# A change to a kernel

A Trainium2 kernel in raw Bass. Each change is traced through the code before it is run; then its result is given, and at the end why.

## The inputs

From the reference program:

~~~python
D_MODEL = 1024
BATCH = 1
SEQ = 512
DEPTH = 1
D_HEAD = 64
NSA_HEADS = 8
NSA_KV_HEADS = 2
NSA_GROUP = NSA_HEADS // NSA_KV_HEADS
D_NSA = NSA_HEADS * D_HEAD
D_KV = NSA_KV_HEADS * D_HEAD
N_BRANCH = 3
N_GATES = NSA_HEADS * N_BRANCH
CMP_BLOCK = 32
CMP_STRIDE = 16
CMP_HIDDEN = 256
SEL_BLOCK = 64
SEL_TOPK = 16
WINDOW = 512
Q_BLOCK = 64
GMLP_GROUPS = 8
GMLP_GROUP_DIM = 64
D_GMLP = GMLP_GROUPS * GMLP_GROUP_DIM
CHUNK = 128
D_MIX = D_NSA + D_GMLP
D_PROJ = D_NSA + 6 * D_KV + N_GATES + 2 * D_GMLP
SPLITS = (D_NSA, D_NSA + D_KV, D_NSA + 2 * D_KV, D_NSA + 3 * D_KV, D_NSA + 4 * D_KV, D_NSA + 5 * D_KV, D_NSA + 6 * D_KV, D_NSA + 6 * D_KV + N_GATES)
REL_BUCKETS = 32
REL_MAX_DIST = 128
D_FF = 2816
CONV_WIDTH = 3
EPS = 1e-6
NEG_INF = -1e30
FORCED_SCORE = 1e4
_first_inputs = first_inputs
_narrow_inputs = first_inputs
DEPTH_2 = 2
CHUNK_2 = 64
Q_BLOCK_2 = 128
ROPE_THETA = 10000.0
RMS_EPS = 1e-6
A_HEADS = D_MODEL // 128
A_HEAD_DIM = 64
IDX_HEADS = 8
def setup_inputs(seed=0):
    out = dict(first_inputs(seed))
    for name, value in second_inputs(seed + 1).items():
        if name != "x":
            out[name + "_2"] = value
    for name, value in third_inputs(seed + 2).items():
        if name != "x":
            out[name + "_3"] = value
    return out
def setup_inputs(seed=0):
    import zlib
    import numpy as np
    out = dict(_drawn_inputs(seed))
    spreads = {}
    factors = {'cmp_b1_k': 3.767, 'k_norm_cmp': 2.838}
    for name, (base, spread) in spreads.items():
        noise = np.random.default_rng([zlib.crc32(name.encode()), seed]).standard_normal(out[name].shape)
        drawn = base * np.exp(spread * noise) if base else spread * noise
        out[name] = jnp.asarray(drawn.astype(out[name].dtype))
    for name, factor in factors.items():
        out[name] = (out[name] * factor).astype(out[name].dtype)
    return out
~~~

## The kernel

This version passes the check below. Parts that the changes do not touch are left out, as marked.

~~~python
import math
from contextlib import ExitStack, contextmanager
import numpy as np
import concourse.bass as bass
from concourse import mybir
from concourse.alu_op_type import AluOpType as ALU
F32 = mybir.dt.float32
ACT = mybir.ActivationFunctionType
AX_X = mybir.AxisListType.X
P = 128
T = 512
TT = T // P
# ... lines 13 to 23 left out
UNIT = 2048
# ... lines 25 to 45 left out
        self.psum = nc.alloc_psum_tensor("psum", [P, BANKS, BANK], F32)
# ... lines 47 to 101 left out
    def __init__(self, engine, sem, base=0):
        self.engine, self.sem, self.base, self.n = engine, sem, base, 0
# ... lines 104 to 113 left out
    engine.nop(nofuse=True)
# ... lines 115 to 122 left out
def round_unit(core, act, sems, c, half, per, a=1, n=UNIT):
    loaded, rounded, used = sems[0:2], sems[2:4], sems[6:8]
    act.wait_ge(loaded[half], 16 * c + 16)
    act.wait_ge(used[half], per * c + 1)
    hi = core.w_hi[:, half, :].rearrange("p (a b) -> p a b", a=a)[:, :, 0:n]
    core.nc.scalar.activation(hi, core.raw(half, a)[:, :, 0:n], ACT.Copy).then_inc(rounded[half], 1)
def rest_unit(core, dve, sems, c, half, a=1, n=UNIT):
    rounded, split = sems[2:4], sems[4:6]
    dve.wait_ge(rounded[half], c + 1)
    hi, lo = (w[:, half, :].rearrange("p (a b) -> p a b", a=a)[:, :, 0:n] for w in (core.w_hi, core.w_lo))
    core.nc.vector.tensor_tensor(lo, core.raw(half, a)[:, :, 0:n], hi.bitcast(F32), ALU.subtract
                                 ).then_inc(split[half], 1)
def load_following(core, sp, sems, following, done):
    for half, (a, src) in enumerate(following or ()):
# ... lines 137 to 141 left out
        a, src = following[0]
# ... lines 143 to 145 left out
        a, src = following[0]
# ... lines 147 to 155 left out
        starts.update(loaded0=16, loaded1=16)
    if prepared == SPLIT:
        starts.update(rounded0=1, split0=2)
# ... lines 159 to 166 left out
def walk(engine, n, visit, ahead=None, first=None):
# ... lines 168 to 183 left out
    nc.tensor.matmul(bank, l_hi, r_hi, start=start, stop=False)
    nc.tensor.matmul(bank, l_hi, r_lo, start=False, stop=False)
    return nc.tensor.matmul(bank, l_lo, r_hi, start=False, stop=stop)
def seen(core, half, a, k, lo, hi):
    b = UNIT // a
    return [w[:, half, k * b + lo:k * b + hi] for w in (core.w_hi, core.w_lo)]
DH = 64
LAYERS_2 = 2
A_HEADS, IDX_HEADS, IDX_DIM, B_HEADS = 8, 8, 32, 4
# ... lines 193 to 207 left out
class Ring:
    SEMS = ("loaded0", "loaded1", "rounded0", "rounded1", "split0", "split1", "used0", "used1")
    STARTS = {"split0": 1, "split1": 1, "used0": 1, "used1": 1}
    def __init__(self, core, sems, ready=0, turn=0):
        self.core = core
        self.loaded, self.rounded, self.split, self.used = sems[0:2], sems[2:4], sems[4:6], sems[6:8]
# ... lines 214 to 216 left out
class Units:
    def __init__(self, ring, counts, uses):
        self.ring, self.core = ring, ring.core
# ... lines 220 to 231 left out
    def round(self, act, c, half, per, a=1, n=UNIT):
# ... lines 233 to 235 left out
        hi = self.core.w_hi[:, s, :].rearrange("p (a b) -> p a b", a=a)[:, :, 0:n]
        self.core.nc.scalar.activation(hi, self.core.raw(s, a)[:, :, 0:n], ACT.Copy).then_inc(r.rounded[s], 1)
    def rest(self, dve, c, half, a=1, n=UNIT):
        s, r = self.slots[half], self.ring
        dve.wait_ge(r.rounded[s], self.at[half] + c + 1)
        hi, lo = (w[:, s, :].rearrange("p (a b) -> p a b", a=a)[:, :, 0:n] for w in (self.core.w_hi, self.core.w_lo))
        self.core.nc.vector.tensor_tensor(lo, self.core.raw(s, a)[:, :, 0:n], hi.bitcast(F32), ALU.subtract
# ... lines 243 to 250 left out
    def seen(self, half, a, k, lo, hi):
        return seen(self.core, self.slots[half], a, k, lo, hi)
    def used(self, ins, half):
        ins.then_inc(self.ring.used[self.slots[half]], 1)
class Rows:
# ... lines 256 to 258 left out
    def __init__(self, ring, src, tiles, weight, sems, source_ready=None, banks_free=None, order=FIRST, paired=False):
        self.core, self.src, self.weight, self.order = ring.core, src, weight, order
# ... lines 261 to 287 left out
        core, units = self.core, self.units
# ... lines 289 to 303 left out
        core, units = self.core, self.units
# ... lines 305 to 321 left out
    def split_source(self, act, c, half):
# ... lines 323 to 327 left out
        self.core.nc.scalar.activation(self.core.s_hi[:, s, :, :], self.src[:, bass.ds(4 * c + 2 * half, 2), :], ACT.Copy
# ... lines 329 to 372 left out
class Turn:
    SEMS = ("turned", "stored_act", "stored_dve")
    def __init__(self, core, jobs, others, ident, sems):
        self.core, self.jobs, self.ident, self.others = core, list(others) + list(jobs), ident, len(others)
# ... lines 377 to 406 left out
    def on_scalar(self, act, soon):
        for n in range(0, len(self.jobs), 2):
            if (n < self.soon) == soon:
                dst, src, scale = self.views(act, n)
                self.core.nc.scalar.activation(dst, src, ACT.Copy, scale=scale).then_inc(self.stored_act, 1)
# ... lines 412 to 419 left out
        self.core, self.rows, self.merged, self.gate, self.factor, self.loads = core, rows, merged, gate, factor, loads
# ... lines 421 to 459 left out
class FirstUnit:
    SEMS = ("first_loaded", "first_rounded")
    PIECES = 4
    def __init__(self, core, slot, units, free_after, round_at, rest_at):
        self.core, self.slot, self.units, self.free_after = core, slot, units, free_after
        self.round_at, self.rest_at = round_at, rest_at
    def take(self, sems):
        self.loaded, self.rounded = sems
# ... lines 468 to 474 left out
    def piece(self, i):
        lo, hi = i * UNIT // self.PIECES, (i + 1) * UNIT // self.PIECES
        return (self.core.raw(self.slot, 1)[:, 0, lo:hi], self.core.w_hi[:, self.slot, lo:hi],
                self.core.w_lo[:, self.slot, lo:hi])
    def on_scalar(self, act, n):
        if n in self.round_at:
            i = self.round_at.index(n)
            raw, hi, lo = self.piece(i)
            if i == 0:
                act.wait_ge(self.loaded, 16 * len(self.units))
            self.core.nc.scalar.activation(hi, raw, ACT.Copy).then_inc(self.rounded, 1)
    def on_vector(self, dve, n):
        if n in self.rest_at:
            i = self.rest_at.index(n)
            raw, hi, lo = self.piece(i)
            dve.wait_ge(self.rounded, i + 1)
            self.core.nc.vector.tensor_tensor(lo, raw, hi.bitcast(F32), ALU.subtract)
class Norm:
    SEMS = ("residual", "gained", "rested", "squared", "summed", "sum_ready", "mean_ready", "root_ready", "inverted")
    def __init__(self, core, ones, rows, gain, by_token, sems):
        self.core, self.ones, self.rows, self.gain, self.by_token = core, ones, rows, gain, by_token is not None
# ... lines 496 to 504 left out
    def gain_up(self, act, k):
        act.wait_ge(self.residual, k + 1)
        self.core.nc.scalar.activation(self.core.h_hi[:, k, :], self.core.x[:, k, :], ACT.Copy,
# ... lines 508 to 569 left out
        self.core, self.norm, self.weights, self.hidden = ring.core, norm, (gate_w, up_w), hidden
# ... lines 571 to 584 left out
        core = self.core
# ... lines 586 to 720 left out
class Seven(Gated):
    PLAIN = 3
    SEMS = Gated.SEMS + ("in_11", "in_12_0", "in_12_1", "in_21_0", "in_21_1", "in_22_0", "in_22_1", "normed", "sums", "half_used",
                         "sum_rounded", "sum_split", "combined", "rounded", "split", "multiplied", "kept", "gate_added",
# ... lines 725 to 731 left out
    def __init__(self, ring, norm, gate_w, up_w, hidden, conv, sems):
# ... lines 733 to 735 left out
        (self.normed, self.sums, self.half_used, self.sum_rounded, self.sum_split, self.combined, self.rounded, self.split,
         self.multiplied, self.kept, self.gate_added, self.up_added, self.high_added, self.low_silus, self.high_silus
         ) = sems[plain + 7:]
        core, K, H = self.core, self.HALF_K, self.HALF_T
# ... lines 740 to 784 left out
        gate, up, both = self.banks(q)
# ... lines 786 to 869 left out
        core, K, H = self.core, self.HALF_K, self.HALF_T
# ... lines 871 to 894 left out
    def round_block(self, act, n):
# ... lines 896 to 909 left out
        self.core.nc.scalar.activation(self.slot_view(self.core.w_hi, n), self.raw_of(n), ACT.Copy).then_inc(self.rounded, 1)
# ... lines 911 to 914 left out
    def rest_block(self, dve, n):
        dve.wait_ge(self.rounded, n + 1)
        hi, lo = self.slot_view(self.core.w_hi, n), self.slot_view(self.core.w_lo, n)
        self.core.nc.vector.tensor_tensor(lo, self.raw_of(n), hi.bitcast(F32), ALU.subtract).then_inc(self.split, 1)
# ... lines 919 to 940 left out
    def round_tokens(self, act, i):
        raw, (hi, lo) = self.token_splits()[i]
# ... lines 943 to 947 left out
        self.core.nc.scalar.activation(hi, raw, ACT.Copy).then_inc(self.sum_rounded, 1)
    def rest_tokens(self, dve, i):
        raw, (hi, lo) = self.token_splits()[i]
        dve.wait_ge(self.sum_rounded, i + 1)
        self.core.nc.vector.tensor_tensor(lo, raw, hi.bitcast(F32), ALU.subtract).then_inc(self.sum_split, 1)
# ... lines 953 to 969 left out
    def keep(self, act, q, j):
# ... lines 971 to 976 left out
        self.core.nc.scalar.activation(to, self.tiles(self.bank_of(self.PRODUCTS * q + j)), ACT.Copy, scale=-1.0 if negative else 1.0
# ... lines 978 to 1118 left out
class Tokens:
    SEMS = ("stored",)
    def __init__(self, ring, norm, weight, dst, sems):
        self.core, self.norm, self.weight, self.dst = ring.core, norm, weight, dst
# ... lines 1123 to 1133 left out
        core, n = self.core, CHUNKS_2[c][1]
# ... lines 1135 to 1176 left out
    def store(self, act, c, m):
# ... lines 1178 to 1181 left out
        to, bank = self.dst[:, m, at:at + n], self.bank(c, m)
# ... lines 1183 to 1186 left out
        self.core.nc.scalar.activation(to, bank, ACT.Copy, scale=self.norm.stat[:, m:m + 1]).then_inc(self.stored, 1)
# ... lines 1188 to 1213 left out
class Select:
    SEMS = ("flipped", "rounded", "rested", "doubled", "dotted", "relued", "weighed", "scaled", "masked", "picked", "dve_steps", "pool_steps")
# ... lines 1216 to 1222 left out
    def __init__(self, core, picker, pr, stored, rope, chunk_mask, ident, sems):
        self.core, self.picker, self.pr, self.stored, self.rope = core, picker, pr, stored, rope
        self.chunk_mask, self.ident = chunk_mask, ident
        (self.flipped, self.rounded, self.rested, self.doubled, self.dotted, self.relued, self.weighed, self.scaled, self.masked, self.picked,
# ... lines 1227 to 1235 left out
    def parts(self, n):
        hi, twice, lo = (self.qT[IDX_DIM * r:IDX_DIM * (r + 1), n, :] for r in range(3))
        return (hi, twice, lo) if n < IDX_HEADS else (hi, lo, twice)
# ... lines 1239 to 1250 left out
        core, nc = self.core, self.core.nc
# ... lines 1252 to 1273 left out
    def on_scalar(self, act, s, m):
        core, nc = self.core, self.core.nc
        for g, n in self.heads_at(s, m):
            act.wait_ge(self.flipped, g + 1)
            nc.scalar.activation(self.parts(n)[0], self.turned(g, n), ACT.Copy).then_inc(self.rounded, 1)
# ... lines 1279 to 1285 left out
    def on_vector(self, dve, s):
# ... lines 1287 to 1295 left out
        for m in range(4):
            for g, n in self.heads_at(s, m):
                hi, twice, lo = self.parts(n)
                dve.wait_ge(self.rounded, self.place(n) + 1)
                nc.vector.tensor_tensor(lo, self.turned(g, n), hi.bitcast(F32), ALU.subtract).then_inc(self.rested, 1)
# ... lines 1301 to 1320 left out
    def on_pool(self, pool):
        for n in sorted(range(IDX_HEADS + 1), key=self.place):
            hi, twice, lo = self.parts(n)
            pool.wait_ge(self.rounded, self.place(n) + 1)
            self.core.nc.gpsimd.tensor_copy(twice, hi).then_inc(self.doubled, 1)
# ... lines 1326 to 1331 left out
class Final:
# ... lines 1333 to 1336 left out
        self.core, self.ident, self.ones, self.rows, self.gain, self.out = core, ident, ones, rows, gain, out
# ... lines 1338 to 1392 left out
    def squares(self, act):
# ... lines 1394 to 1401 left out
        for n in self.BY_ACT:
            t = self.jobs[n][0]
            act.wait_ge(self.turned, n + 1)
            nc.scalar.activation(self.part(self.y, n), self.bank(n), ACT.Copy, scale=self.stat[:, 2, t:t + 1]
# ... lines 1406 to 1427 left out
def dense_chain(core, ones, src, out_w, gain, gate, up, down, conv=None, after=None, final=None, prepared=LOADED, turn=None, gated_sum=None,
                spans=None):
# ... lines 1430 to 1445 left out
    starts.update(ring_loaded0=16, ring_loaded1=0 if prepared == FIRST_SPLIT else 16, ring_rounded0=int(prepared >= SPLIT))
    if gated_sum:
        starts.update(ring_split0=2)
# ... lines 1449 to 1553 left out
def flip(core, jobs, ident, following=None, loaded=False, writes=()):
    nc = core.nc
    with stage(nc, "turned", "stored_act", "stored_dve", "written", *UNIT_SEMS,
# ... lines 1557 to 1588 left out
        def _(act):
            if loaded:
                round_following(core, act, sems, following, 0, 1)
            store(act, 0, lambda to, what, scale: nc.scalar.activation(to, what, ACT.Copy, scale=scale))
# ... lines 1593 to 1728 left out
def attend_layer(core, scratch_at, ident, pr, q_at, k_at, q_split, k_hi, k_lo, v_of, bias_of, out_of, width, scale, dve_from,
# ... lines 1730 to 1769 left out
        src = split_bank(j)[j % 2 * DH:(j % 2 + 1) * DH]
# ... lines 1771 to 1773 left out
    begun_starts = dict(split_turned=early // 2, rounded=early, rested=early, doubled_act=1, doubled_dve=1, copied1=32)
    with stage(nc, "split_turned", "rounded", "rested", "scored", "biased", "exp_done", "turned", "stored_act", "stored_dve",
               "weighed", "inverted", "out_done", "doubled_act", "doubled_dve", "copied0", "copied1", *(first.SEMS if first else ()), *beside.SEMS,
               starts={**beside.STARTS, **(begun_starts if begun else {})}) as (
            block, split_turned, rounded, rested, scored, biased, exp_done, turned, stored_act, stored_dve,
# ... lines 1779 to 1797 left out
        def _(sp):
            for u in range(2 if begun else 1, units + (2 if follow else 0)):
# ... lines 1800 to 1805 left out
                for ready, k in ((rounded, k_hi), (rested, k_lo)):
# ... lines 1807 to 1830 left out
                if n < steps:
                    u, t, nk = n // TT, tile(n), keys(n)
                    if n % TT == 0:
                        pe.wait_ge(rested, split_of(u, True) + 1)
                        if u:
                            pe.wait_ge(copied[u % 2], 32 * ((u + 1) // 2))
                        else:
                            pe.wait_ge(doubled_act, 1)
                            pe.wait_ge(doubled_dve, 1)
                    if n >= DEPTH:
                        pe.wait_ge(biased, n - DEPTH + 1)
                    q = q_split[:, spot(u), t * P:(t + 1) * P]
                    nc.tensor.matmul(core.bank(n % DEPTH)[:, 0:nk], q, k_hi[:, spot(u), 0:nk], start=True, stop=False)
                    nc.tensor.matmul(core.bank(n % DEPTH)[:, 0:nk], q, k_lo[:, spot(u), 0:nk], start=False, stop=True
                                     ).then_inc(scored, 1)
                if lag <= n < steps + lag:
                    s = n - lag
                    pe.wait_ge(exp_done, s + 1)
                    if s >= 2:
                        stored(pe, s - 2)
                    for k in range(0, keys(s), P):
                        mm = nc.tensor.transpose(core.bank(3 + s % 2)[:, k:k + P], pb[:, s % DEPTH, k:k + P], ident)
                    mm.then_inc(turned, 1)
                if n >= lag + 2:
                    s = n - lag - 2
                    u, t, g = s // TT, tile(s), s // per_bank
                    at = t % per_bank * stride
                    stored(pe, s)
                    if s == 0:
                        beside.wait_ones(pe)
                        pe.wait_ge(rested, early)
                    if g >= 2:
                        pe.wait_ge(out_done, g - 1)
                    for c in range(t + 1):
                        mm = nc.tensor.matmul(core.bank(6 + g % 2)[:, at:at + columns],
                                              pt[:, s % DEPTH, c * P:(c + 1) * P], v_of(u, c, columns),
                                              start=(c == 0), stop=(c == t))
                    mm.then_inc(weighed, 1)
                if split_after(n) and split_after(n) % 2 == 0:
                    split_two(split_after(n))
        @block.vector
        def _(dve):
            def rest(j):
                src, hi, lo = parts(j)
                dve.wait_ge(rounded, place(j) + 1)
                if j % (2 * units) == 0:
                    nc.vector.tensor_tensor(k_lo[DH:P, spot(unit_of(j)), :], src, hi.bitcast(F32), ALU.subtract).then_inc(doubled_dve, 1)
                nc.vector.tensor_tensor(lo, src, hi.bitcast(F32), ALU.subtract).then_inc(rested, 1)
            def finish(g):
                bank = core.bank(6 + g % 2).rearrange("p (t w) -> p t w", t=per_bank)
                f = factors[:, g % 2, 0:per_bank].unsqueeze(2)
                dve.wait_ge(weighed, per_bank * (g + 1))
                nc.vector.reciprocal(f, bank[:, :, width:width + 1]).then_inc(inverted, 1)
                dve.wait_ge(inverted, g + 1)
                nc.vector.tensor_tensor(out_of(g ^ 1 if width > DH else g), bank[:, :, 0:width], f.broadcast_to([P, per_bank, width]), ALU.mult
                                        ).then_inc(out_done, 1)
            for j in () if begun else first_order:
                rest(j)
            for n in range(steps + lag + 3):
                if n < steps:
                    u, t, nk = n // TT, tile(n), keys(n)
                    dve.wait_ge(scored, n + 1)
                    if n == 0:
                        beside.wait_bias(dve)
                    if n >= DEPTH:
                        dve.wait_ge(exp_done, n - DEPTH + 1)
                    nc.vector.tensor_tensor_reduce(sb[:, n % DEPTH, 0:nk], core.bank(n % DEPTH)[:, 0:nk], bias_of(u, t, nk),
                                                   -scale, -PICKED, ALU.add, ALU.min, stats[:, n % 4, :]
                                                   ).then_inc(biased, 1)
                    beside.on_vector(dve, n)
                    if first:
                        first.on_vector(dve, n)
                if n and split_after(n - 1):
                    rest(split_after(n - 1))
                if lag <= n < steps + lag and by_dve(n - lag):
                    store(dve, n - lag, nc.vector.tensor_copy).then_inc(stored_dve, 1)
                if n >= lag + 3 and (n - lag - 3) % per_bank == per_bank - 1:
                    finish((n - lag - 3) // per_bank)
        @block.scalar
        def _(act):
# ... lines 1911 to 1919 stand in the diff
                if n >= lag and not by_dve(n - lag):
                    store(act, n - lag, nc.scalar.copy).then_inc(stored_act, 1)
                if n < steps:
                    nk = keys(n)
                    act.wait_ge(biased, n + 1)
                    if n >= DEPTH:
                        act.wait_ge(turned, n - DEPTH + 1)
                    nc.scalar.activation(pb[:, n % DEPTH, 0:nk], sb[:, n % DEPTH, 0:nk], ACT.Exp, scale=-1.0,
                                         bias=stats[:, n % 4, :]).then_inc(exp_done, 1)
                    beside.on_scalar(act, n)
                    if first:
                        first.on_scalar(act, n)
                if split_after(n):
                    rounding(split_after(n))
def column_parts(core, rows_at, groups):
    loads, jobs = [], []
    for entries, dst in groups:
        width, at = entries[0].shape[1], 0
        tiles = -(-sum(src.shape[0] for src in entries) // P)
        rows = core.work(rows_at, tiles, P)
        rows_at += tiles * P
        for src in entries:
            done = 0
            while done < src.shape[0]:
                n = min(src.shape[0] - done, P - at % P)
                loads.append((rows[at % P:at % P + n, at // P, 0:width], src[done:done + n, :]))
                at += n
                done += n
        jobs.append(([rows[0:min(P, at - P * c), c, 0:width] for c in range(tiles)], dst[0:width, 0:at], 1.0))
    return loads, jobs
Q_HEADS, KV = 8, 2
GROUP = Q_HEADS // KV
D_Q, D_KV = Q_HEADS * DH, KV * DH
Q_COL = 0
KC_COL = Q_COL + D_Q
VC_COL, KS_COL, VS_COL, KW_COL, VW_COL = (KC_COL + D_KV * n for n in range(1, 6))
GATE_COL = VW_COL + D_KV
BRANCHES = 3
U_COL = GATE_COL + Q_HEADS * BRANCHES
D_GMLP = 512
V_COL = U_COL + D_GMLP
D_PROJ = V_COL + D_GMLP
CMP_BLOCK, CMP_STRIDE, CMP_HIDDEN = 32, 16, 256
CMP_N = (T - CMP_BLOCK) // CMP_STRIDE + 1
REL_BUCKETS, REL_MAX_DIST = 32, 128
SGU_GROUPS = 8
BIAS_ROW = T + P
CMP_ROWS = 32
class HeadNorm:
    SEMS = ("squared", "summed", "mean_ready", "root_ready", "inverted", "scaled")
    def __init__(self, core, squares, scaled, ms, sems):
        self.core, self.squares, self.parts, self.ms = core, squares, scaled, ms
        self.squared, self.summed, self.mean_ready, self.root_ready, self.inverted, self.scaled = sems
    def sums(self, dve):
        v = self.core.nc.vector
        for n, (x, square, by_head, at) in enumerate(self.squares):
            if n:
                dve.wait_ge(self.summed, n)
            v.tensor_tensor(square, x, x, ALU.mult).then_inc(self.squared, 1)
            dve.wait_ge(self.squared, n + 1)
            v.tensor_reduce(self.ms[:, 0, at], by_head, AX_X, ALU.add).then_inc(self.summed, 1)
        dve.wait_ge(self.summed, len(self.squares))
        v.tensor_scalar(self.ms[:, 0, :], self.ms[:, 0, :], 1.0 / DH, EPS, ALU.mult, ALU.add).then_inc(self.mean_ready, 1)
    def root(self, act):
        act.wait_ge(self.mean_ready, 1)
        self.core.nc.scalar.activation(self.ms[:, 1, :], self.ms[:, 0, :], ACT.Sqrt).then_inc(self.root_ready, 1)
    def scale(self, dve):
        v = self.core.nc.vector
        dve.wait_ge(self.root_ready, 1)
        v.reciprocal(self.ms[:, 2, :], self.ms[:, 1, :]).then_inc(self.inverted, 1)
        dve.wait_ge(self.inverted, 1)
        for x, at in self.parts:
            v.tensor_tensor(x, x, self.ms[:, 2, at].unsqueeze(2).broadcast_to([P, x.shape[1], DH]), ALU.mult
                            ).then_inc(self.scaled, 1)
def middle_stage(core, ident, pr, w1, w2, w_sgu, gain_row, keep, pe_cols, b1_cols, sgu_cols, heads_cols, kc, kc_both, blocked,
                 mixed, q_split, k_hi, k_lo, scores_at, bias, gates, row_valid):
    nc = core.nc
    pairs_n = CMP_BLOCK // 2
    N = KV * CMP_N
    tiles = CMP_HIDDEN // P
# ... lines 2000 to 2026 left out
    with stage(nc, "cols_ready", "valid_ready", "paired", "pair_act", "pair_dve", "sgu_turned", "w_ready", "blocks_ready",
# ... lines 2028 to 2034 left out
            plain_ready, plain_stored, hidden_ready, hidden_stored, compressed, squared, summed, mean_v,
            root_v, inverse_v, gained, mixed_ready, gated, cleared, scores_cleared, keys_ready,
            values_ready, squared_c, summed_c, mean_c, root_c, inverse_c, normed_c, q_turned, q_rounded,
            q_rested, k_turned, k_rounded, k_rested, k_copied, c_turned, c_rounded, c_rested, c_copied,
            scored, biased, complete, top_ready, shifted, exp_done, row_summed, row_inverted, row_gated,
            weighted, turned, turned_out, weighed, stored_act, stored_dve):
        @block.sync
        def _(sp):
            def double(v, sem):
                sp.dma_start(v[DH:P].bitcast(F32), v[0:DH].bitcast(F32)).then_inc(sem, 16)
            sp.wait_ge(c_rounded, KV)
            double(kc_hi[:, :, 0:CMP_N], c_copied)
            sp.wait_ge(c_rested, KV)
            double(kc_lo[:, :, 0:CMP_N], c_copied)
            sp.wait_ge(k_rounded, 2 * KV)
            double(k_hi, k_copied)
            sp.wait_ge(k_rested, 2 * KV)
            double(k_lo, k_copied)
            sp.wait_ge(c_copied, 32)
            sp.wait_ge(k_copied, 32)
        @block.tensor
        def _(pe):
            def flip(bank, col, heads=1):
                for t in range(TT):
                    mm = nc.tensor.transpose(core.bank(bank)[0:heads * DH, t * P:(t + 1) * P], pr[:, t, col:col + heads * DH], ident)
                return mm
            def multiply_blocks(kind, first, end):
                for c in range(first, end):
                    mm = nc.tensor.matmul(core.bank(6 + kind)[0:N, 0:CMP_HIDDEN], blocks[:, kind * pairs_n + c, :],
                                          w1[kind][:, c, :], start=(c == 0), stop=(c == pairs_n - 1))
                if end == pairs_n:
                    mm.then_inc(plain_ready, 1)
            def turn_hidden(kind):
                pe.wait_ge(w_ready, 2)
                pe.wait_ge(plain_stored, kind + 1)
                for m in range(tiles):
                    mm = nc.tensor.transpose(core.bank(4 + kind)[:, m * P:m * P + N], plain[:, kind, m * P:(m + 1) * P],
                                             ident[0:N, 0:N])
                mm.then_inc(hidden_ready, 1)
            def compress(kind):
                pe.wait_ge(hidden_stored, tiles * (kind + 1))
                for g in range(KV):
                    for k in range(tiles):
                        mm = nc.tensor.matmul(core.bank(6 + kind)[0:CMP_N, g * DH:(g + 1) * DH],
                                              hid[:, 2 * kind + k, g * CMP_N:(g + 1) * CMP_N], w2[:, 2 * kind + k, :],
                                              start=(k == 0), stop=(k == tiles - 1))
                mm.then_inc(compressed, 1)
            def flip_queries(first, end):
                for h in range(first, end, 2):
                    if h == 4:
                        pe.wait_ge(pair_act, 2 * KV)
                    if h == 6:
                        pe.wait_ge(pair_dve, 2 * KV)
                    flip((2 + h // 2) % 4, Q_COL + h * DH, 2).then_inc(q_turned, 1)
            def score(t):
                if t == 1:
                    pe.wait_ge(hidden_stored, 2 * tiles)
                if t == 3:
                    pe.wait_ge(values_ready, KV * GROUP)
                for h in range(Q_HEADS):
                    mm = nc.tensor.matmul(core.bank(4 + t)[:, 2 * h * CMP_ROWS:2 * (h + 1) * CMP_ROWS],
                                          q_split[:, h, t * P:(t + 1) * P],
                                          kc_both[:, h // GROUP, :, :].rearrange("p s n -> p (s n)"), start=True, stop=True)
                mm.then_inc(scored, 1)
            def turn(t):
                pe.wait_ge(gated, 2 * t + 2)
                pe.wait_ge(weighted, t + 1)
                for g in range(KV):
                    mm = nc.tensor.transpose(core.bank(t)[:, g * P:(g + 1) * P],
                                             scores[:, t, g * GROUP:(g + 1) * GROUP, :].rearrange("p h n -> p (h n)"), ident)
                mm.then_inc(turned, 1)
            def weigh(t):
                pe.wait_ge(turned_out, t + 1)
                for g in range(KV):
                    mm = nc.tensor.matmul(core.bank(4 + t)[:, g * GROUP * DH:(g + 1) * GROUP * DH],
                                          turned_to[:, t, g * P:(g + 1) * P], blocked[:, g, :], start=True, stop=True)
                mm.then_inc(weighed, 1)
            for kind, lo in enumerate((KC_COL, VC_COL)):
                flip(kind, lo, KV).then_inc(paired, 1)
            for g in range(SGU_GROUPS):
# ... lines 2115 to 2127 stand in the diff
            multiply_blocks(1, 0, pairs_n // 2)
            pe.wait_ge(normed_c, 1)
            for g in range(KV):
                nc.tensor.transpose(k_bank(g), kc[0:CMP_N, g, :], ident[0:CMP_N, 0:CMP_N]).then_inc(c_turned, 1)
            multiply_blocks(1, pairs_n // 2, pairs_n)
            turn_hidden(1)
            pe.wait_ge(gained, TT)
            pe.wait_ge(k_rested, 2 * KV)
            for g in range(SGU_GROUPS):
                mm = nc.tensor.matmul(core.bank(g // 2)[:, g % 2 * TT * width:(g % 2 + 1) * TT * width], w_T[:, g, :],
                                      pr[:, :, V_COL + g * width:V_COL + (g + 1) * width], start=True, stop=True)
                if g % 2:
                    mm.then_inc(mixed_ready, 1)
            compress(1)
            pe.wait_ge(c_copied, 32)
            pe.wait_ge(c_rested, KV)
            pe.wait_ge(cleared, 3)
            for t in range(TT):
                score(t)
            for t in range(TT + 1):
                if t < TT:
                    turn(t)
                if t:
                    weigh(t - 1)
        @block.gpsimd
        def _(pool):
            nc.gpsimd.memset(blocked, 0.0).then_inc(cleared, 1)
            for pad in pads:
                nc.gpsimd.memset(pad.bitcast(F32), 0.0).then_inc(cleared, 1)
            pool.wait_ge(sgu_turned, 2)
            pool.wait_ge(w_ready, 2)
            pool.wait_ge(gained, TT)
            nc.gpsimd.memset(scores, NEG).then_inc(scores_cleared, 1)
        @block.scalar
        def _(act):
            def round_query(h):
                act.wait_ge(q_turned, h // 2 + 1)
                nc.scalar.activation(q_split[0:DH, h, :], query_bank(h), ACT.Copy).then_inc(q_rounded, 1)
            def activate(kind):
                act.wait_ge(hidden_ready, kind + 1)
                for m in range(tiles):
                    n = kind * tiles + m
                    nc.scalar.activation(hid[:, n, :], core.bank(4 + kind)[:, m * P:m * P + N], ACT.Gelu_apprx_tanh,
                                         bias=b1_cols[:, n:n + 1]).then_inc(hidden_stored, 1)
            def turned_store(t):
                act.wait_ge(turned, t + 1)
                nc.scalar.copy(turned_to[:, t, :], core.bank(t)[:, 0:KV * P]).then_inc(turned_out, 1)
            for g in range(KV):
                act.wait_ge(paired, 1)
                nc.scalar.copy(pair[0][0:DH, g, :], core.bank(0)[row_of(g), :]).then_inc(pair_act, 1)
                nc.scalar.copy(pair[0][DH:P, g, 0:T - 1], core.bank(0)[row_of(g), 1:T]).then_inc(pair_act, 1)
            for t in range(TT):
                nc.scalar.activation(sq_v[:, t, :], v_of(t), ACT.Square).then_inc(squared, 1)
            act.wait_ge(mean_v, 1)
            nc.scalar.activation(ms_v[:, 1, :], ms_v[:, 0, :], ACT.Sqrt).then_inc(root_v, 1)
            nc.scalar.activation(warm, ident[:, 0:1], ACT.Gelu_apprx_tanh)
            for h in range(4):
                round_query(h)
            activate(0)
            for h in range(4, Q_HEADS):
                round_query(h)
            act.wait_ge(mean_c, 1)
            nc.scalar.activation(ms_c[:, 1, :], ms_c[:, 0, :], ACT.Sqrt).then_inc(root_c, 1)
            for j, (col, row, scale) in enumerate(k_jobs):
                act.wait_ge(k_turned, j + 1)
                nc.scalar.activation(k_hi[0:DH, row, :], key_bank(j), ACT.Copy, scale=scale).then_inc(k_rounded, 1)
            for g in range(KV):
                act.wait_ge(c_turned, g + 1)
                nc.scalar.activation(kc_hi[0:DH, g, 0:CMP_N], k_bank(g), ACT.Copy, scale=heads_cols[0:DH, 1:2]
                                     ).then_inc(c_rounded, 1)
            activate(1)
            act.wait_ge(compressed, 2)
            act.wait_ge(cleared, 1)
            for g in range(KV):
                for r in range(GROUP):
                    nc.scalar.copy(blocked[CMP_ROWS * r:CMP_ROWS * r + CMP_N, g, r * DH:(r + 1) * DH],
                                   core.bank(7)[0:CMP_N, g * DH:(g + 1) * DH]).then_inc(values_ready, 1)
            for t in range(TT):
                act.wait_ge(shifted, t + 1)
                nc.scalar.activation(scores[:, t], scores[:, t], ACT.Exp).then_inc(exp_done, 1)
                if t >= 2:
                    turned_store(t - 2)
            turned_store(TT - 2)
            turned_store(TT - 1)
            for t in (0, 2):
                act.wait_ge(weighed, t + 1)
                nc.scalar.copy(mixed[:, t, 0:D_Q], core.bank(4 + t)[:, 0:D_Q]).then_inc(stored_act, 1)
        @block.vector
        def _(dve):
            v = nc.vector
            def pair_copy(g):
                dve.wait_ge(paired, 2)
                v.tensor_copy(pair[1][0:DH, g, :], core.bank(1)[row_of(g), :]).then_inc(pair_dve, 1)
                v.tensor_copy(pair[1][DH:P, g, 0:T - 1], core.bank(1)[row_of(g), 1:T]).then_inc(pair_dve, 1)
            def make_blocks(kind):
                dve.wait_ge((pair_act, pair_dve)[kind], 2 * KV)
                half = pairs_n // 2
                for g in range(KV):
                    x = pair[kind][:, g, :].rearrange("p (n s) -> p s n", s=CMP_STRIDE)
                    for hh in range(2):
                        c = kind * pairs_n + half * hh
                        v.tensor_tensor(blocks[:, c:c + half, g * CMP_N:(g + 1) * CMP_N], x[:, 0:CMP_STRIDE:2, hh:hh + CMP_N],
                                        pe_cols[:, c:c + half].unsqueeze(2).broadcast_to([P, half, CMP_N]), ALU.add
                                        ).then_inc(blocks_ready, 1)
            def plain_copy(kind):
                dve.wait_ge(plain_ready, kind + 1)
                v.tensor_copy(plain[:, kind, :], core.bank(6 + kind)[0:N, 0:CMP_HIDDEN]).then_inc(plain_stored, 1)
            def rest_query(h):
                dve.wait_ge(q_rounded, h + 1)
                v.tensor_tensor(q_split[DH:P, h, :], query_bank(h), q_split[0:DH, h, :].bitcast(F32), ALU.subtract
                                ).then_inc(q_rested, 1)
            def rest_key(j):
                col, row, scale = k_jobs[j]
                dve.wait_ge(k_rounded, j + 1)
                v.scalar_tensor_tensor(out=k_lo[0:DH, row, :], in0=key_bank(j), scalar=scale,
                                       in1=k_hi[0:DH, row, :].bitcast(F32), op0=ALU.mult, op1=ALU.subtract).then_inc(k_rested, 1)
            def spread(x):
                return x.unsqueeze(2).broadcast_to([P, Q_HEADS, CMP_ROWS])
            def front(t):
                n = (P * (t + 1) - CMP_BLOCK) // CMP_STRIDE + 1
                lo = T - P - P * t + first_end
                both = core.bank(4 + t).rearrange("p (h s n) -> p h s n", h=Q_HEADS, s=2)
                dve.wait_ge(scored, t + 1)
                v.tensor_tensor(scores[:, t, :, 0:n], both[:, :, 0, 0:n],
                                bias[:, :, lo:lo + CMP_STRIDE * (n - 1) + 1:CMP_STRIDE], ALU.add).then_inc(biased, 1)
                dve.wait_ge(biased, t + 1)
                v.tensor_tensor(scores[:, t, :, 0:n], scores[:, t, :, 0:n], both[:, :, 1, 0:n], ALU.add
                                ).then_inc(complete, 1)
                dve.wait_ge(complete, t + 1)
                v.tensor_reduce(top[:, t, :], scores[:, t], AX_X, ALU.max).then_inc(top_ready, 1)
                dve.wait_ge(top_ready, t + 1)
                v.tensor_tensor(scores[:, t], scores[:, t], spread(top[:, t, :]), ALU.subtract).then_inc(shifted, 1)
            def back(t):
                f = factor[:, t, :]
                dve.wait_ge(exp_done, t + 1)
                v.tensor_reduce(total[:, t, :], scores[:, t], AX_X, ALU.add).then_inc(row_summed, 1)
                dve.wait_ge(row_summed, t + 1)
                v.reciprocal(f, total[:, t, :]).then_inc(row_inverted, 1)
                dve.wait_ge(row_inverted, t + 1)
                v.tensor_tensor(f, f, gates[:, t, 0:Q_HEADS * BRANCHES:BRANCHES], ALU.mult).then_inc(row_gated, 1)
                dve.wait_ge(row_gated, t + 1)
                v.tensor_tensor(scores[:, t], scores[:, t], spread(f), ALU.mult).then_inc(weighted, 1)
            v.tensor_scalar(heads_cols[0:DH, 1:4], heads_cols[0:DH, 1:4], heads_cols[0:DH, 0:1], DH ** -0.5,
# ... lines 2271 to 2341 left out
        self.core, self.plan, self.banks, self.staging = ring.core, plan, banks, staging
# ... lines 2343 to 2373 left out
        core, f = self.core, half * KD // 2 + k
# ... lines 2375 to 2457 left out
class Begin:
    SEMS = ("constants_in", "x_in", "bias_in", "cols_in", "rest_in", "table_ready", "rows_made", "rows_stored", "rows_saved",
            "shifted_in", "turned", "kept_act", "kept_dve", "cols_turned", "cols_kept", "squared", "mean_ready", "root_ready",
            "inverted", "rounded", "rested", "made", "kept", "gates_done", "later_in",
            *(f"q_{n}" for n in HeadNorm.SEMS), *(f"k_{n}" for n in HeadNorm.SEMS))
    JOB_BANKS = (5, 7)
    def __init__(self, core, a, ident, ones, x, constants, first_cols, others, bias, rows_dram, at, later, columns, gates,
                 head_norms, sems):
        self.later, self.columns, self.gates = later, columns, gates
        self.core, self.a, self.ident, self.ones, self.xt, self.bias, self.rows_dram = core, a, ident, ones, x, bias, rows_dram
        self.constants, self.others = constants, others
        self.cols_loads, self.cols_job = first_cols
        (self.constants_in, self.x_in, self.bias_in, self.cols_in, self.rest_in, self.table_ready, self.rows_made,
         self.rows_stored, self.rows_saved, self.shifted_in, self.turned, self.kept_act, self.kept_dve, self.cols_turned,
         self.cols_kept, self.squared, self.mean_ready, self.root_ready, self.inverted, self.rounded, self.rested, self.made,
# ... lines 2473 to 2485 left out
        for dst, src in self.constants[0:2]:
# ... lines 2487 to 2493 left out
        for dst, src in self.cols_loads:
# ... lines 2495 to 2498 left out
        for dst, src in self.constants[2:] + self.others[0]:
# ... lines 2500 to 2506 left out
        for dst, src in self.later:
            sp.dma_start(dst, src).then_inc(self.later_in, 16)
    def turn(self, pe):
        nc, core = self.core.nc, self.core
# ... lines 2511 to 2534 left out
        for src in sources:
# ... lines 2536 to 2557 left out
    def round(self, act, k):
# ... lines 2559 to 2561 left out
        self.core.nc.scalar.activation(self.core.h_hi[:, k, :], self.core.x[:, k, :], ACT.Copy, scale=self.gain[:, k:k + 1]
                                       ).then_inc(self.rounded, 1)
# ... lines 2564 to 2583 left out
    def rest(self, dve, k):
        dve.wait_ge(self.rounded, k + 1)
        if k % 2:
            dve.wait_ge(self.kept_dve, k // 2 + 1)
        self.core.nc.vector.scalar_tensor_tensor(out=self.core.h_lo[:, k, :], in0=self.core.x[:, k, :], scalar=self.gain[:, k:k + 1],
                                                 in1=self.core.h_hi[:, k, :].bitcast(F32), op0=ALU.mult, op1=ALU.subtract
                                                 ).then_inc(self.rested, 1)
# ... lines 2591 to 2634 left out
class FirstColumns(Columns):
# ... lines 2636 to 2647 left out
        core, f, n = self.core, half * KD // 2 + k, self.width(c)
# ... lines 2649 to 2651 left out
    def store(self, act, c, rider):
# ... lines 2653 to 2655 left out
        for m in range(4):
# ... lines 2657 to 2659 left out
            if plain:
                ins = nc.scalar.activation(self.pr[:, m, at:at + plain], self.bank(4 * c + m)[:, 0:plain], ACT.Copy, scale=scale)
# ... lines 2662 to 2789 left out
    begin_stage(core, w_in, pr, a=a, ident=ident, ones=ones, x=core.work(0, TT, D), constants=constants,
                first_cols=(first_loads, first_jobs[0]), others=others, bias=bias, rows_dram=scratch_dram, at=scratch_at,
                later=later, gates=gates, head_norms=(q_views, k_views))
# ... lines 2793 to 2843 left out
        self.core = core
# ... lines 2845 to 2865 left out
        self.core, self.picker, self.picks, self.chunk_mask, self.loads = core, picker, picks, chunk_mask, loads
# ... lines 2867 to 2872 left out
        for dst, src in self.loads:
# ... lines 2874 to 2903 left out
        self.core, self.ob, self.mixed, self.lam, self.words = core, ob, mixed, lam, words
# ... lines 2905 to 2920 left out
        for dst, src in self.loads:
# ... lines 2922 to 2990 left out
    core.const_used = WORK_AT - 4 * DH - 10
# ... lines 2992 to 3069 left out
class States:
# ... lines 3071 to 3092 left out
        self.core, self.columns, self.ident, self.keep, self.d_skip = core, columns, ident, keep, d_skip
# ... lines 3094 to 3135 left out
        engine.wait_ge(self.emptied_dve, sum(self.by_dve(k, w) for _, k, w in self.JOBS[0:n + 1]))
# ... lines 3137 to 3147 left out
        for dst, src in self.small_loads:
# ... lines 3149 to 3170 left out
        core, nc = self.core, self.core.nc
        n, bank = self.index[kind, which], self.bank(kind, which)
# ... lines 3173 to 3242 left out
    def keep_y(self, act, k):
        self.wait_made(act, "turn_y", k)
        self.core.nc.scalar.activation(self.y_T[:, k, :], self.bank("turn_y", k), ACT.Copy, scale=self.norm_cols[:, k:k + 1]
                                       ).then_inc(self.emptied_act, 1)
    def scale_y(self, act, t, g):
        y = self.xs[:, t, g * 4 * P:(g + 1) * 4 * P]
        n = g * TT + t
        self.core.nc.scalar.activation(y, y, ACT.Copy, scale=self.ms[:, 2, n:n + 1]).then_inc(self.scaled_act, 1)
# ... lines 3251 to 3255 left out
    def on_scalar(self, act, s):
        nc = self.core.nc
        if s == 0:
            act.wait_ge(self.small_in, 16 * len(self.small_loads))
            nc.scalar.activation(self.small_hi, self.small_w.rearrange("p k n -> p (k n)"), ACT.Copy
# ... lines 3261 to 3334 left out
        bank = self.bank("small", 0)
# ... lines 3336 to 3423 left out
        bank, to = self.bank("state", (g, j)), self.state[:, j, :]
# ... lines 3425 to 3510 left out
class TwoNorms:
    SEMS = ("paired", "residual", "squared", "total", "mean_ready", "root_ready", "steps", "inverted", "diag_act", "diag_dve",
            "spread", "whole", "rounded", "rested", "final")
    def __init__(self, core, ident, ones, rows, first, second, words, sems):
        self.core, self.ident, self.ones, self.rows, self.first, self.second = core, ident, ones, rows, first, second
        self.pair = words[:, 0:2 * KD].rearrange("p (k c) -> p k c", c=2)
        self.both = words[:, 2 * KD:3 * KD]
        self.warm = words[:, 3 * KD:3 * KD + 1]
        (self.paired, self.residual, self.squared, self.total, self.mean_ready, self.root_ready, self.steps_sem, self.inverted,
         self.diag_act, self.diag_dve, self.spread, self.whole, self.rounded, self.rested, self.final) = sems
# ... lines 3521 to 3566 left out
    def roots(self, act):
# ... lines 3568 to 3572 left out
        for t in range(TT):
            nc.scalar.activation(self.diag[:, 0, t, :], self.ident, ACT.Copy, scale=s[:, 5, t:t + 1]).then_inc(self.diag_act, 1)
# ... lines 3575 to 3585 left out
        self.core.nc.vector.scalar_tensor_tensor(out=self.full[:, k, :], in0=self.core.x[:, k, :], scalar=self.both[:, k:k + 1],
                                                 in1=self.core.bank(6), op0=ALU.mult, op1=ALU.mult).then_inc(self.whole, 1)
    def round(self, act, k):
        act.wait_ge(self.whole, k + 1)
        self.core.nc.scalar.activation(self.core.h_hi[:, k, :], self.full[:, k, :], ACT.Copy).then_inc(self.rounded, 1)
    def rest(self, dve, k):
        dve.wait_ge(self.rounded, k + 1)
# ... lines 3593 to 3598 left out
        self.core.nc.vector.scalar_tensor_tensor(out=x, in0=x, scalar=self.first[:, k:k + 1], in1=self.core.bank(7),
                                                 op0=ALU.mult, op1=ALU.mult).then_inc(self.final, 1)
# ... lines 3601 to 3762 left out
class Deltas:
# ... lines 3764 to 3845 left out
    def round_states(self, act, half):
        act.wait_ge(self.states_in[half], 16)
        self.columns.wait_source_free(act, half, self.STATES[0] // 2)
        self.core.nc.scalar.activation(self.half_states(self.core.h_hi, half), self.half_states(self.states, half), ACT.Copy
# ... lines 3850 to 4053 left out
class Inputs:
# ... lines 4055 to 4077 left out
    def scale(self, act, t):
        act.wait_ge(self.factor_ready, 1)
        for h in range(G_HEADS):
            ins = self.core.nc.scalar.activation(self.heads(self.k_in, t)[:, h, :], self.heads(self.k_tok, t)[:, h, :],
                                                 ACT.Copy, scale=self.both[:, t, h:h + 1])
# ... lines 4083 to 4099 left out
    def store(self, act, h, bank):
        act.wait_ge(self.w_ready, h + 1)
        self.core.nc.scalar.activation(self.minus_w_T[:, h, :], self.core.bank(bank), ACT.Copy, scale=-1.0
# ... lines 4103 to 4204 left out
class SpanNorm:
# ... lines 4206 to 4260 left out
    def keep(self, act, i):
        t, g = i % TT, i // TT
        act.wait_ge(self.turned, i + 1)
        self.core.nc.scalar.activation(self.o_T[:, self.HEADS * g:self.HEADS * (g + 1), t * P:(t + 1) * P],
                                       self.core.bank(self.bank(i)).rearrange("p (k i) -> p k i", k=self.HEADS), ACT.Copy,
# ... lines 4266 to 4294 left out
def delta_scan(core, ident, q_T, v_tok, tail_k, inverse_T, minus_w_T, attn_T, last_decay, o_T, spans, loads, first):
# ... lines 4296 to 4304 left out
    with stage(nc, *FirstUnit.SEMS, "fresh_ready", "fresh_stored", "out_ready", "step_ready", "out_stored", "state_ready",
               "source_rounded", "extra_in", *spans.SEMS) as (
            block, loaded, rounded, fresh_ready, fresh_stored, out_ready, step_ready, out_stored, state_ready,
            source_rounded, extra_in, *own):
        spans.take(own)
        first.take((loaded, rounded))
# ... lines 4311 to 4357 left out
        def _(act):
            for n, (t, h) in enumerate(order):
# ... lines 4360 to 4373 left out
                if n in (28, 29):
                    act.wait_ge(spans.kept, spans.SPLIT_READY)
                    nc.scalar.activation(core.s_hi[:, 0, n - 28, :], o_T[:, n - 28, :], ACT.Copy).then_inc(source_rounded, 1)
# ... lines 4377 to 4479 left out
def third_block(core, a, third, ident, ones, out):
# ... lines 4481 to 4492 left out
    plan = ([third.qkv_chunk(c) for c in range(1, KQ // 4)]
# ... lines 4494 to 4497 left out
            + [(Columns.BY_FEATURE, lambda k, c=c: third.w_proj_s(k, c * BANK, BANK),
                lambda m, c=c: states_out_dram[:, 4 * c + m, :], ACT.Copy, None) for c in range(2)])
# ... lines 4500 to 4587 left out
~~~

## The check

Each version is built for the chip and then run in the instruction-level simulator with its race detector on. The run must end, and the outputs must be finite and agree with the reference within bounds. A version can fail by a data race, a semaphore race, a deadlock, NaN or inf, wrong values, a read of memory that it has not written, or a refusal by the build. The simulator fills memory that was never written with NaN and refuses most reads of bytes that still belong to an earlier tile.

## Change 1, to the kernel above

~~~diff
--- before.py
+++ after.py
@@ -1911,9 +1911,9 @@
             def rounding(j):
                 src, hi, lo = parts(j)
                 act.wait_ge(split_turned, j // 2 + 1)
+                nc.scalar.activation(hi, src, ACT.Copy).then_inc(rounded, 1)
                 if j % (2 * units) == 0:
                     nc.scalar.activation(k_hi[DH:P, spot(unit_of(j)), :], src, ACT.Copy).then_inc(doubled_act, 1)
-                nc.scalar.activation(hi, src, ACT.Copy).then_inc(rounded, 1)
             for j in () if begun else first_order:
                 rounding(j)
             for n in range(steps + lag):
@@ -2115,13 +2115,14 @@
                 mm = nc.tensor.transpose(core.bank(4 + g // 4)[:, g % 4 * P:(g % 4 + 1) * P], w_sgu[:, g, :], ident)
                 if g % 4 == 3:
                     mm.then_inc(sgu_turned, 1)
-            flip_queries(0, 4)
+            flip_queries(0, 6)
             pe.wait_ge(blocks_ready, 4)
             multiply_blocks(0, 0, pairs_n)
-            flip_queries(4, Q_HEADS)
+            flip_queries(6, Q_HEADS)
             turn_hidden(0)
-            compress(0)
             for j, (col, row, scale) in enumerate(k_jobs):
+                if j == KV:
+                    compress(0)
                 pe.wait_ge(q_rested, 2 * j + 2)
                 flip((2 + j) % 4, col).then_inc(k_turned, 1)
             pe.wait_ge(blocks_ready, 8)
~~~

### Trace

1. The diff, hunk by hunk.
 - Hunk 1, `rounding(j)` in `attend_layer`: the `hi` rounding, which increments `rounded`, now precedes the extra copy into `k_hi[DH:P, ...]`, which increments `doubled_act`. Both read `src`, a slice of `split_bank(j)` in PSUM.
 - Hunk 2a, PE queue of `middle_stage`: the query flips for h=4 (bank 0) move ahead of `multiply_blocks(0, ...)`; h=6 (bank 1) stays behind.
 - Hunk 2b, same queue: `compress(0)` (bank 6, `hidden_stored`, `compressed`) moves from before the key flips to between j=1 and j=2.

2. Hunk 2a, banks. `flip_queries(0, 6)` takes h=0, 2, 4, so `(2 + h // 2) % 4` gives banks 2, 3, 0. At h=4 the line `pe.wait_ge(pair_act, 2 * KV)` asks for 4. The scalar queue increments `pair_act` twice per g over two g, and each increment is attached to a copy out of bank 0. All four reads of bank 0 are therefore complete before PE writes it. h=6 still waits for `pair_dve` at 4 before bank 1 is overwritten.

3. Hunk 2a, progress. Could the earlier wait hold up something that `pair_act` needs? The scalar copies need only `paired` at 1, and both `paired` flips precede on PE. `q_turned` reaches 3 before `multiply_blocks(0, ...)` and 4 after it. The waits `h // 2 + 1` still count pairs 1 to 4 in the same sequence. `make_blocks(0)` also waits only for `pair_act`. No cycle appears.

4. Hunk 2b, banks. `compress(0)` writes bank 6, which `multiply_blocks(0, ...)` filled and `plain_copy(0)` read. `turn_hidden(0)` waits for `plain_stored` 1 ahead of it on PE, so the overwrite is ordered. The key flips use banks 2 and 3 for j=0 and 1, with `q_rested` at 2 and 4; neither touches bank 6.

5. Hunk 2b, progress. Can `compressed` now wait on something that waits on it? j=0 and j=1 need `q_rested` 4, so vector rests of queries 0 to 3. Their roundings stand in `for h in range(4)`, before `activate(0)`, with nothing there waiting on `compressed`. `compress(0)` then needs `hidden_stored` 2 from `activate(0)`, which needs `hidden_ready` 1 from the earlier `turn_hidden(0)`. On the scalar queue `mean_c` comes after query 7's rounding. j=2 and j=3 need `q_rested` 6 and 8, as before. The main vector sequence is left out: a cycle would require a wait on `compressed` placed before `rest_query(3)`, and the printed lines do not show one.

6. Hunk 1, counts. `rounded` still gains one per j and `doubled_act` one where `j % (2 * units) == 0`. PE waits `pe.wait_ge(doubled_act, 1)` before the first score of unit 0, so the upper half of `k_hi` is complete before that score reads it. The SBUF result keeps its ordering.

7. Hunk 1, the PSUM reads, j=0. Scalar now issues `hi <- src` with `rounded`, then `k_hi[DH:P] <- src`. The vector queue holds `dve.wait_ge(rounded, place(j) + 1)`, then reads the same `src` in the `k_lo[DH:P, ...]` subtraction and again for `lo`. Formerly `rounded` came from the second scalar instruction. The Trainium skill states that the ScalarE queue is strict FIFO, so its last read of the bank preceded the vector reads. Now the increment releases the vector engine just as scalar starts another pass over the same 64 partitions of the same bank. Does any line separate them? `doubled_act` is waited on only by PE; neither `rest(j)` nor the scalar queue waits on the other here. Nothing orders them.

8. Whether two reads matter. The Trainium skill's PSUM page says that a ScalarE read with a VectorE read in one bank and quadrant raises `PSUM_COLLISION`, and that colliding reads mostly return wrong data. The neighbouring job j=1 reads the other half, `j % 2 * DH`, so it lies in different quadrants. The new overlap is in the same ones. It needs the path with `begun` false, through `for j in () if begun else first_order`; the calls are left out.

9. Reuse of the bank. A later `split_two` that waits only for `rested` could now overwrite `src` under the copy. Its body is left out, so this remains open.

10. Weighing. Hunk 2 holds on the printed lines, with an unseen vector order as residual doubt. Hunk 1 leaves a scalar and a vector access to one bank and quadrant unordered. The forecast is a PSUM bank conflict, with real doubt whether the detector counts a pair of reads and whether the unbegun path runs.

Verdict before the run: it fails with a data race (chance of passing: 43 in 100).

### Result

The version failed with a data race.

~~~text
PsumBankConflict: PSUM bank conflict (core 0): DVE READ(psum) and the earlier Activation READ(psum) both use PSUM bank 5, partitions 0-31, and nothing orders them: the earlier instruction is Activation instruction #446 and engine DVE is only synchronized with Activation instructions through #445.
Prior Instruction I-7367 : ACT Activation out=[dt.float32r@second_k_hi_6649_set+262144:[[4096, 64], [1, 512]]] in=[dt.float32@psum_set+2560:[[4096, 64], [1, 512]], 0, 1, 0] func=ActivationFunctionType.Copy  update:S[doubled_act_I-6651]++1
Current Instruction I-7164 : DVE TensorTensor wait:S[rounded_I-6651]>=1 out=[dt.float32r@second_k_lo_6650_set+262144:[[4096, 64], [1, 512]]] in=[dt.float32@psum_set+2560:[[4096, 64], [1, 512]], dt.float32@second_k_hi_6649_set:[[4096, 64], [1, 512]]] op=AluOpType.subtract  update:S[doubled_dve_I-6651]++1
~~~

## Trying a fix

Step 7 found it: Activation #446 is the `doubled_act` copy, and DVE's `rounded` wait reaches only #445, so both read bank 5, partitions 0-31, unordered. `rest(j)` must await that copy before either subtraction; a wait there, unlike restoring the order, keeps hunk 1.

~~~diff
--- before.py
+++ after.py
@@ -1875,4 +1875,5 @@
                 dve.wait_ge(rounded, place(j) + 1)
                 if j % (2 * units) == 0:
+                    dve.wait_ge(doubled_act, j // (2 * units) + 1)
                     nc.vector.tensor_tensor(k_lo[DH:P, spot(unit_of(j)), :], src, hi.bitcast(F32), ALU.subtract).then_inc(doubled_dve, 1)
                 nc.vector.tensor_tensor(lo, src, hi.bitcast(F32), ALU.subtract).then_inc(rested, 1)
~~~

The count is 1 at j=0, and scalar's copy needs nothing from this vector wait, so no cycle forms. Both subtractions follow the wait, and a later `rested` now also covers the scalar copy, which closes step 9. With `begun`, `doubled_act` starts at 1, consistent with the formula. Residual doubt is the left-out vector order of `middle_stage`, where hunk 2 could hide a second fault; a pass is likely. Chance of passing: 88 in 100.

The patched version passed the check.

The run confirms that no conflict or deadlock remains in the check; the patched version was not run on a chip. The wait cures the fault: both subtractions read the bank that the copy reads. It gives up the vector engine's early release at such a job, while the scalar order of hunk 1 stays. That `rested` "closes step 9", and that the formula fits `begun`, rest partly on left-out lines. Hunk 2 was not tested alone.

## Why change 1 failed

The Trainium skill's PSUM page gives the rule: accesses by two engines to one PSUM bank and quadrant must be ordered, two reads included. Before the change, `rounded` sat on the later of the two scalar reads and so covered both.

If the two reads overlap in time on a chip, they raise `PSUM_COLLISION` and mostly return wrong data. This kernel on a chip: not run.

The trace in hindsight. Step 7 decided it: it named the exact pair and the lost cover of `rounded`. Steps 2 and 4 hold on recount: banks 2, 3, 0 for `flip_queries(0, 6)`, of which only the flip for h=4 into bank 0 is moved, banks 2 and 3 for j=0 and 1, and `pair_act` at 4.

The result settles step 10's doubts about hunk 1: the detector counts two reads, and the path with `begun` false runs at least once. Step 9 stays open for the failing order; in the patched version a `split_two` that waits for `rested` would also be ordered after the scalar copy. Step 5's doubt rested on the left-out vector order; the patched version keeps the changed PE order and completes, so no deadlock shows there.

To carry over. When one engine's accesses to one PSUM bank and quadrant change order, check that every other engine's access there is still ordered against all of them. The increment that it waits for may now sit on the earlier one; read against read also conflicts.
